# A change to a kernel

A Trainium2 kernel in raw Bass. Each change is traced through the code before it is run; then its result is given, and at the end why.

## The inputs

From the reference program:

~~~python
D_MODEL = 1024
BATCH = 1
SEQ = 256
DEPTH = 2
GRID_W = 64
CTX_LEN = 256
N_EVEN = (DEPTH + 1) // 2
N_ODD = DEPTH // 2
N_MOD = 6
FNET_GROUPS = 4
FNET_GROUP_DIM = 128
FNET_WIDTH = FNET_GROUPS * FNET_GROUP_DIM
NA_HEADS = 8
NA_HEAD_DIM = 64
NA_WIDTH = NA_HEADS * NA_HEAD_DIM
NA_KH_MAX = 8
NA_KW = 16
EVEN_IN_WIDTH = FNET_WIDTH + 3 * NA_WIDTH
EVEN_MIX_WIDTH = FNET_WIDTH + NA_WIDTH
GQA_Q_HEADS = 12
GQA_KV_HEADS = 3
GQA_HEAD_DIM = 64
GQA_Q_WIDTH = GQA_Q_HEADS * GQA_HEAD_DIM
GQA_KV_WIDTH = GQA_KV_HEADS * GQA_HEAD_DIM
Q_BLOCK = 128
ROPE_THETA = 10000.0
S5_GROUPS = 16
S5_GROUP_DIM = 16
S5_WIDTH = S5_GROUPS * S5_GROUP_DIM
S5_STATE = 64
S5_DT_MIN = 0.001
S5_DT_MAX = 0.1
ODD_IN_WIDTH = GQA_Q_WIDTH + 2 * GQA_KV_WIDTH + S5_WIDTH
ODD_MIX_WIDTH = GQA_Q_WIDTH + S5_WIDTH
D_FF_DENSE = 2816
N_EXPERTS = 8
TOP_K = 2
D_FF_EXPERT = 3584
EPS = 1e-6
NEG_INF = -1e30
kernel_name = 'hybrid_fourier_natten_gqa_s5_moe_dit'
~~~

The reference program's inputs, by name, type and shape:

~~~text
x: float32 [1, 256, 1024]
c: float32 [1, 1024]
ctx: float32 [1, 256, 1024]
c_ctx: float32 [1024]
ev_mod_w: float32 [1, 1024, 6144]
ev_mod_b: float32 [1, 6144]
ev_norm_mix: float32 [1, 1024]
ev_norm_ffn: float32 [1, 1024]
ev_w_in: float32 [1, 1024, 2048]
ev_q_gain: float32 [1, 64]
ev_k_gain: float32 [1, 64]
ev_rpb: float32 [1, 8, 15, 31]
ev_w_out: float32 [1, 1024, 1024]
ev_ffn_w1: float32 [1, 1024, 2816]
ev_ffn_w3: float32 [1, 1024, 2816]
ev_ffn_w2: float32 [1, 2816, 1024]
od_mod_w: float32 [1, 1024, 6144]
od_mod_b: float32 [1, 6144]
od_norm_mix: float32 [1, 1024]
od_norm_ffn: float32 [1, 1024]
od_w_in: float32 [1, 1024, 1408]
od_q_gain: float32 [1, 64]
od_k_gain: float32 [1, 64]
od_s5_a_re: float32 [1, 2, 16, 64]
od_s5_a_im: float32 [1, 2, 16, 64]
od_s5_log_step: float32 [1, 2, 16]
od_s5_b_re: float32 [1, 2, 16, 64, 16]
od_s5_b_im: float32 [1, 2, 16, 64, 16]
od_s5_c_re: float32 [1, 2, 16, 16, 64]
od_s5_c_im: float32 [1, 2, 16, 16, 64]
od_s5_d: float32 [1, 256]
od_s5_glu_w: float32 [1, 256, 256]
od_s5_glu_b: float32 [1, 256]
od_w_out: float32 [1, 1024, 1024]
od_router_w: float32 [1, 1024, 8]
od_router_b: float32 [1, 8]
od_exp_w1: float32 [1, 8, 1024, 3584]
od_exp_w3: float32 [1, 8, 1024, 3584]
od_exp_w2: float32 [1, 8, 3584, 1024]
~~~

## The kernel

This version passes the check below. Parts that the changes do not touch are left out, as marked.

~~~python
from contextlib import ExitStack
import numpy as np
import concourse.bass as bass
from concourse import mybir
F32 = mybir.dt.float32
F32R = mybir.dt.float32r
I32 = mybir.dt.int32
ALU = mybir.AluOpType
ACT = mybir.ActivationFunctionType
AX = mybir.AxisListType.X
P = 128
D = 1024
DC = D // P
SEQ = CTX = 256
GRID_W = 64
LAT_TILES, TILES = SEQ // P, (SEQ + CTX) // P
TOK = SEQ + CTX
HD = 64
# ... lines 19 to 22 left out
PAIRS = S5_GROUPS // 2
UNITS = 2 * PAIRS
FF = 2816
FC = FF // P
NE, FE = 8, 3584
# ... lines 28 to 52 left out
C_ID, C_REV, C_TRI, C_ONE, C_IOTA, C_MASK, C_COS, C_SIN = 0, 128, 256, 384, 512, 640, 704, 832
C_SEL, C_E16, C_ALL = 960, 962, 978
V_NORM, V_MODB, V_ARE, V_AIM, V_STEP, V_D, V_GLUB = 0, 32, 128, 144, 160, 176, 178
V_HEAD, V_RB, V_RW, V_ALL = 180, 436, 444, 508
# ... lines 57 to 59 left out
CHUNK, TAU = 8, 9
# ... lines 61 to 65 left out
def constants():
# ... lines 67 to 75 left out
    c[:, C_MASK:C_MASK + GRID_W] = np.where((k >= start) & (k < start + NA_KW), 0.0, -1e30)
# ... lines 77 to 96 left out
def build(nc, a, out):
    ctx = ExitStack()
    with ctx:
        def sb(name, shape, dt=F32):
            return ctx.enter_context(nc.sbuf_tensor(name, shape, dt))
        def sem(name):
            return ctx.enter_context(nc.semaphore(name))
        bank = [ctx.enter_context(nc.psum_tensor(f"bank{i}", [P, 512], F32)) for i in range(8)]
# ... lines 105 to 112 left out
        X = sb("X", [P, TILES, D])
        with ExitStack() as mixing:
            def mix(name, shape, dt=F32):
                return mixing.enter_context(nc.sbuf_tensor(name, shape, dt))
            S = mix("S", [P, 6656])
            HT = mix("HT", [P, 4096])
            B = mix("B", [P, FC * TOK])
        with ExitStack() as dense:
            def ffn(name, shape, dt=F32):
                return dense.enter_context(nc.sbuf_tensor(name, shape, dt))
            GF = ffn("GF", [P, 2, D])
# ... lines 124 to 127 left out
        with ExitStack() as moe:
            def exp(name, shape, dt=F32):
                return moe.enter_context(nc.sbuf_tensor(name, shape, dt))
# ... lines 131 to 140 stand in the diff
        mod = [sb(f"mod{i}", [P, 48, 2]) for i in range(2)]
        coef = sb("coef", [P, 4, DC, 2])
        ss = sb("ss", [P, TILES])
# ... lines 144 to 146 left out
        warm = sb("warm", [P, 1])
        rsum = sb("rsum", [P, 4])
        rinv = sb("rinv", [P, 4])
# ... lines 150 to 155 stand in the diff
        xn = B[:, 0:TILES * D].rearrange("p (t d) -> p t d", t=TILES)
        hn = B[:, 0:4 * TOK * 4].rearrange("p (n t c) -> p n t c", n=4, t=TILES)
        oT = B[:, 2048:2048 + DC * TOK].rearrange("p (c t) -> p c t", c=DC)
        G = S[:, 0:2 * D].rearrange("p (s d) -> p s d", s=2)
# ... lines 160 to 166 left out
        bias_raw = B[:, 8192:9216].rearrange("p (b n) -> p b n", b=2)
        prob = S[:, 1024:2560].rearrange("p (b n) -> p b n", b=3)
        pT = S[:, 2560:4608].rearrange("p (b h n) -> p b h n", b=2, h=2)
        s5v = sb("s5v", [P, 32, UNITS])
        flag = sb("flag", [P, 1], I32)
        qn = B[:, 0:1536].rearrange("p (t c) -> p t c", t=2)
        kn = B[:, 1536:3072].rearrange("p (t h b d) -> p t h b d", t=TILES, h=KVH, b=2)
        vn = B[:, 3072:3840].rearrange("p (t c) -> p t c", t=TILES)
        un = B[:, 3840:4864].rearrange("p (t c) -> p t c", t=TILES)
        oTo = B[:, 4864:6912].rearrange("p (c t) -> p c t", c=DC)
        gluw = B[:, 1536:2048].rearrange("p (k n) -> p k n", k=2)
# ... lines 178 to 188 left out
        prod = [S[:, 0:1152], B[:, 9216:10368]]
        rot0 = [B[:, 9216 + 1024 * c:10240 + 1024 * c].rearrange("p (u a) -> p u a", u=UNITS) for c in range(2)]
# ... lines 191 to 194 left out
        W_E = B[:, 6912:11008].rearrange("p (u c s) -> p u c s", u=UNITS, c=2)
        U = X[:, 2:4, :].rearrange("p b n -> p (b n)")[0:SEQ // 4, :].rearrange("p (b n) -> p b n", b=CHUNK)
        U2 = B[0:SEQ // 4, 4864:6912].rearrange("p (g m) -> p g m", g=S5_GROUPS)
# ... lines 198 to 211 left out
        def w_o(u, c, m, rows_):
            at = 576 * (u // 2) + 288 * c + 144 * (u % 2) + 16 * m
            return W_O[rows_, at:at + CHUNK * S5_DIM]
# ... lines 215 to 225 stand in the diff
        cond_landed, vec_landed, cst_landed, x_landed, dft_landed = (
            sem("cond_landed"), sem("vec_landed"), sem("cst_landed"), sem("x_landed"), sem("dft_landed"))
        dve_step, act_step, pool_step = sem("dve_step"), sem("act_step"), sem("pool_step")
        cond_ready, mod_psum, mod_row, mod_turned, mod_ready = (
            sem("cond_ready"), sem("mod_psum"), sem("mod_row"), sem("mod_turned"), sem("mod_ready"))
        coef_ready, square_sum, xn_ready, xn_turned, ht_act, ht_dve = (
            sem("coef_ready"), sem("square_sum"), sem("xn_ready"), sem("xn_turned"), sem("ht_act"), sem("ht_dve"))
        in_psum, in_copied, in_squared, in_summed, in_normed, head_ready = (
            sem("in_psum"), sem("in_copied"), sem("in_squared"), sem("in_summed"), sem("in_normed"), sem("head_ready"))
        qk_turned, qk_act, qk_dve = sem("qk_turned"), sem("qk_act"), sem("qk_dve")
        four_a, four_t, four_b, four_o = sem("four_a"), sem("four_t"), sem("four_b"), sem("four_o")
        bias_landed = [sem("bias0_landed"), sem("bias1_landed")]
        bias_ready, bias_used = sem("bias_ready"), sem("bias_used")
        scores = [sem("scores0"), sem("scores1")]
        row_max, exp_done, prob_ready, prob_turned, pt_ready, o_psum, o_ready = (
            sem("row_max"), sem("exp_done"), sem("prob_ready"), sem("prob_turned"),
            sem("pt_ready"), sem("o_psum"), sem("o_ready"))
        gate_psum, gate_ready = sem("gate_psum"), sem("gate_ready")
        res_psum, res_gated, res_done = sem("res_psum"), sem("res_gated"), sem("res_done")
        ffn_tail = sem("ffn_tail")
        up_silu, g_full, g_hi, g_lo = sem("up_silu"), sem("g_full"), sem("g_hi"), sem("g_lo")
        ht_hi, ht_lo = sem("ht_hi"), sem("ht_lo")
        mean_ready, root_ready = sem("mean_ready"), sem("root_ready")
        s5_rden, s5_raw = sem("s5_rden"), sem("s5_raw")
        prod_saved, rot_saved = [sem("prod0_saved"), sem("prod1_saved")], sem("rot_saved")
        wo_landed, wet_landed, rot_landed, u_saved, u_landed, lag_saved, t_landed = (
            sem("wo_landed"), sem("wet_landed"), sem("rot_landed"), sem("u_saved"), sem("u_landed"),
            sem("lag_saved"), sem("t_landed"))
        pad_ready, lag_psum, lag_ready, we_turned, we_act, we_dve, u_turned, ut_act, ut_dve = (
            sem("pad_ready"), sem("lag_psum"), sem("lag_ready"), sem("we_turned"), sem("we_act"), sem("we_dve"),
            sem("u_turned"), sem("ut_act"), sem("ut_dve"))
        u_act, u_dve = sem("u_act"), sem("u_dve")
        s5_e, s5_e_used, s5_prev, s5_y, y_turned, y5s_ready = (
            sem("s5_e"), sem("s5_e_used"), sem("s5_prev"), sem("s5_y"), sem("y_turned"), sem("y5s_ready"))
        y5_gelu, glu_landed, glu_psum, glu_sig, ssm_ready = (
            sem("y5_gelu"), sem("glu_landed"), sem("glu_psum"), sem("glu_sig"), sem("ssm_ready"))
        logits, top_gap, top_exp, sel_ready, ranks, flag_ready = (
            sem("logits"), sem("top_gap"), sem("top_exp"), sem("sel_ready"), sem("ranks"), sem("flag_ready"))
        pick_ready, pick_turned, gta_act, gta_dve = (
# ... lines 265 to 270 stand in the diff
        e_scatter, e_added, gte_ready = sem("e_scatter"), sem("e_added"), sem("gte_ready")
        final_ready, halves_reused = sem("final_ready"), sem("halves_reused")
        out_done = sem("out_done")
        block = ctx.enter_context(nc.Block())
# ... lines 275 to 307 left out
        def XN(q, t):
            if q == 1:
                return B[:, 6144 + D * t:6144 + D * (t + 1)]
            if q == 2 and t >= 2:
                return B[:, 8704 + D * (t - 2):8704 + D * (t - 1)]
            return xn[:, t, :]
# ... lines 314 to 330 left out
        (R_L, R_EQ, R_L2, R_C, R_O1, R_O2, R_SEL, R_GATE, R_POS, R_POS2, R_T) = range(11)
        @block.sync
        def _(sp):
# ... lines 334 to 374 left out
            def expert_half(e, n, u, wait):
                h = (2 * S_MOE + u) % HALVES
                if wait:
                    sp.wait_ge(unit_done, F_UNITS + E_UNITS * n + u - HALVES + 1)
                    sp.sem_inc(halves_reused, 1)
# ... lines 380 to 403 left out
        def _(pe):
# ... lines 405 to 540 left out
            def gate_row(q, x):
                layer, m, streams = GATES[q]
                s, half = divmod(x, 2)
                k = 2 * sum(GATES[i][2] for i in range(q)) + x
                if k >= 1:
                    pe.wait_ge(gate_ready, k)
# ... lines 547 to 553 left out
            def w_out(slot0, tiles, oTv, r0, gate):
                for b in range(2 * tiles):
                    t, half = divmod(b, 2)
                    if t == 0:
                        wait_slot(pe, slot0 + half)
# ... lines 559 to 569 left out
            def dense_swiglu(r0):
                for u, what in enumerate(F_ORDER):
# ... lines 572 to 588 left out
                    else:
# ... lines 590 to 592 left out
                        if kh == 0:
                            if d == 0 and q:
                                pe.wait_ge(res_gated, r0 + 8 * q - 4)
                            if d == 0 and q == 0:
                                pe.wait_ge(gate_ready, 8)
# ... lines 598 to 713 left out
            def s5_out(q):
# ... lines 715 to 717 left out
                half = slice(64 * (q % 2), 64 * (q % 2) + 64)
                for x in range(5):
                    for j in range(4):
# ... lines 721 to 724 left out
                        else:
                            d, c = divmod(x - 1, 2)
                            u = PAIRS * d + g // 2
                            mm = pe.matmul(o, Sp[half, c, u, :], w_o(u, c, 1 - d, half), start=False, stop=(x == 4))
                if q == 3:
                    mm.then_inc(s5_y, 1)
            def s5_turn():
                pe.wait_ge(y5_gelu, 1)
                for b in range(CHUNK):
                    for h in range(2):
                        mm = pe.matmul(bank[7][64 * h:64 * h + 64, 64 * b:64 * b + 64],
                                       gel[:, 64 * b:64 * b + 64],
                                       ident.rearrange("p (l h a) -> p l h a", l=2, h=2)[:, :, h, :],
# ... lines 738 to 779 left out
            tri, one = cst[:, C_TRI:C_TRI + P], cst[:, C_ONE:C_ONE + P]
            sel = s5v[:, R_SEL, :]
# ... lines 782 to 785 left out
            mm.then_inc(ranks, 1)
            def gather(e, scatters):
                pe.wait_ge(e_added, scatters)
                for h in range(2):
# ... lines 790 to 798 stand in the diff
                pe.wait_ge(heT_lo, W13_SLOTS * n + m + 1)
                for j in range(2):
                    mm = pe.transpose(bank[2 + m % 2][:, j * P:(j + 1) * P], he[:, m % 2, j * P:(j + 1) * P], ident)
                mm.then_inc(e_turned, 1)
            def expert(e, rnd):
                n = e + NE * rnd
                g = F_UNITS + E_UNITS * n
                pe.wait_ge(xe_lo, n + 1 + rnd)
                for u in range(E_UNITS):
# ... lines 808 to 822 left out
                    else:
                        v = u - 2 * W13_SLOTS
                        pe.wait_ge(heT_lo, 2 + W13_SLOTS * n + v + 1)
                        for k in range(2):
                            c = 2 * v + k
                            for h in range(2):
                                for x, (i, j) in enumerate(PASSES):
                                    mm = pe.matmul(bank[4 + h][:, :], heTr[:, i, c, :],
                                                   w[j][:, D * k + 512 * h:D * k + 512 * h + 512],
# ... lines 832 to 839 left out
            def scatter(i, gathers, h):
                if h == 0:
                    pe.wait_ge(gte_ready, i + 1)
                pe.wait_ge(y_lo, 2 * i + h + 1)
                for t in range(2):
# ... lines 845 to 849 left out
                    for j in range(2):
                        mm = pe.matmul(bank[6 + k % 2][:, :], gTe[:, t * P:(t + 1) * P],
                                       yer[:, j, h * 512:(h + 1) * 512], start=(j == 0), stop=(j == 1))
                    mm.then_inc(e_scatter, 1)
            def experts(rnd):
# ... lines 855 to 870 stand in the diff
                pe.wait_ge(gta_dve, 2 * (rnd + 1))
                pe.wait_ge(slot_gates_kept, rnd + 1)
                with pe.Fori(0, NE) as e:
                    expert(e, rnd)
                for h in range(2):
                    scatter(NE + (NE + 1) * rnd, NE + (NE + 1) * rnd, h)
# ... lines 877 to 882 left out
        def _(act):
            act.dma_start(cond, a["cond"]).then_inc(cond_landed, 16)
            act.dma_start(vec[:, :], a["vec"]).then_inc(vec_landed, 16)
            act.dma_start(cst[:, :], a["cst"]).then_inc(cst_landed, 16)
# ... lines 887 to 892 left out
            act.activation(silc, cond.rearrange("p (k s) -> p k s", s=32),
                           ACT.Silu).then_inc(cond_ready, 1)
# ... lines 895 to 914 left out
            def modulate(q):
                layer, sh, sc = NORMS[q][0:3]
                act.wait_ge(coef_ready, q + 1)
                for c in range(0, DC, 2):
# ... lines 919 to 922 left out
                    for s in range(NORMS[q][3] // 2):
                        ins = act.activation(dst[:, s * SEQ:(s + 1) * SEQ], bank[c % 4 + (4 if q == 1 else 0)][:, s * SEQ:(s + 1) * SEQ],
                                             ACT.Identity, bias=mod[layer][:, sh + c, s:s + 1],
                                             scale=coef[:, q, c, s:s + 1])
                    ins.then_inc(ht_act, 1)
                    for cc in (c, c + 1) if q == 1 else ():
                        act.wait_ge(ht_act if cc == c else ht_dve, (DC + cc) // 2 + 1)
                        act.activation(hTr[:, 0, cc, :], hf[:, cc % 4, :], ACT.Copy).then_inc(ht_hi, 1)
            squares(0)
            modulate(0)
            for j in range(16):
                n, t = divmod(j, 4)
                act.wait_ge(in_psum, j + 1)
                if n in (0, 3):
                    act.activation(hn[:, n, t, :], bank[4 + j % 4][:, :], ACT.Copy).then_inc(in_copied, 1)
# ... lines 938 to 942 left out
            for j in range(0, 8, 2):
                act.wait_ge(qk_turned, j + 1)
                act.activation(hT[:, j, :], bank[0][:, :], ACT.Copy).then_inc(qk_act, 1)
            for u in range(8):
# ... lines 947 to 949 left out
                act.activation(T1[:, u % 2, :], bank[4 + u % 2][:, :], ACT.Copy).then_inc(four_t, 1)
            def attention(steps, j0):
                n = len(steps)
                for r in range(n + 1):
# ... lines 954 to 962 left out
                    for h in range(2) if r else ():
# ... lines 964 to 969 left out
                        act.activation(pT[:, k % 2, h, 0:keys], bank[3 + i % 2][:, 0:keys], ACT.Copy).then_inc(pt_ready, 1)
                    if steps is ODD_STEPS:
                        s5_step(r)
            def s5_step(r):
                if r == 8:
                    act.wait_ge(s5_y, 1)
                    for h in range(2):
                        ins = act.activation(gel.rearrange("p (b q h n) -> p h q b n", b=CHUNK, q=2, h=2)[:, h, :, :, :],
                                             bank[6 + h][:, 0:256].rearrange("p (q b n) -> p q b n", q=2, b=CHUNK),
                                             ACT.Gelu_apprx_tanh)
                    ins.then_inc(y5_gelu, 1)
                if r == 9:
                    act.wait_ge(y_turned, 1)
                    for k in range(2):
                        ins = act.activation(y5s[:, k, :].rearrange("p (a b) -> p b a", b=CHUNK),
                                             bank[7][:, :].rearrange("p (b k a) -> p b k a", b=CHUNK, k=2)[:, :, k, :],
                                             ACT.Copy)
                    ins.then_inc(y5s_ready, 1)
                if r == 10:
                    act.wait_ge(glu_psum, 1)
                    for m in range(2):
                        ins = act.activation(y5[:, m, :], bank[6][:, m * SEQ:(m + 1) * SEQ], ACT.Sigmoid,
                                             bias=vec[:, V_GLUB + m:V_GLUB + m + 1])
                    ins.then_inc(glu_sig, 1)
            def gate_row(q, x):
                s, half = divmod(x, 2)
                k = 2 * sum(GATES[i][2] for i in range(q)) + x
                if q and x == 0:
                    act.wait_ge(res_gated, [0, 8, 8 + RES_FFN, 12 + RES_FFN][q])
                if q % 2 == 0 and x == 0:
                    act.wait_ge(prob_turned, 2 * len(EVEN_STEPS) + (2 * len(ODD_STEPS) if q else 0))
                act.wait_ge(gate_psum, k + 1)
                g = (G[:, s, :], GF[:, s, :], G[:, s, :], G2)[q]
                act.activation(g[:, half * 512:(half + 1) * 512], bank[7][:, :], ACT.Copy).then_inc(gate_ready, 1)
            attention(EVEN_STEPS, 0)
            for x in range(4):
                gate_row(0, x)
            def split(g, h):
                act.wait_ge(half_landed[h % HALVES], 16 * (h // HALVES + 1))
                if g >= HALVES:
                    act.wait_ge(unit_done, g - HALVES + 1)
                n = unit_width(g)
                act.activation(part(0, h, n), ring[:, h % HALVES, 0:n], ACT.Copy).then_inc(split_hi, 1)
# ... lines 1013 to 1019 left out
            for u, what in enumerate(F_ORDER):
# ... lines 1021 to 1025 left out
                if m == 0:
                    act.wait_ge(unit_done, u + 1)
                    for f in range(2):
                        if n:
                            act.wait_ge(g_full, 2 * n)
                        act.activation(sil[:, f, :], bank[f][:, :], ACT.Silu).then_inc(up_silu, 1)
                else:
                    for f in range(2):
                        act.wait_ge(g_full, 2 * n + f + 1)
                        act.activation(gTr[:, 0, (2 * n + f) % max(FG), :], gf[:, f, :], ACT.Copy).then_inc(g_hi, 1)
                if u < 4:
                    gate_row(1, u)
            act.activation(warm[:, 0:1], cst[:, C_ONE:C_ONE + 1], ACT.Sqrt)
            squares(2)
            modulate(2)
            for i, (n, t) in enumerate(IN_JOBS):
                act.wait_ge(in_psum, 16 + i + 1)
                ps = bank[4 + i % 4]
                if n == 0:
                    act.activation(un[:, t, :], ps[:, 0:256], ACT.Copy).then_inc(in_copied, 1)
# ... lines 1046 to 1050 left out
                if n == 3:
                    act.activation(vn[:, t, :], ps[:, 192:384], ACT.Copy).then_inc(in_copied, 1)
                root(hss[:, 0:w_ // HD])
            for k in range(1, 8, 2):
                act.wait_ge(we_turned, k + 1)
                act.activation(W_E[:, 2 * k:2 * k + 2, :, :].rearrange("p u c s -> p (u c s)"), bank[2 + k % 3][:, :],
                               ACT.Copy).then_inc(we_act, 1)
            act.wait_ge(u_landed, 16)
            act.activation(U2[:, 0:8, :].rearrange("p g (b n) -> p b g n", b=CHUNK),
                           U[:, :, 0:128].rearrange("p b (g n) -> p b g n", g=8), ACT.Copy).then_inc(u_act, 1)
            act.wait_ge(pad_ready, 1)
            for h in range(2):
                act.wait_ge(u_turned, h + 1)
                act.activation(UT[0][:, 8 * h:8 * h + 8, :].rearrange("p g a -> p (g a)"), bank[6 + h][:, :],
                               ACT.Copy).then_inc(ut_act, 1)
            for j in range(8, 14, 2):
                act.wait_ge(qk_turned, j + 1)
                jj = j - 8
                act.activation(HT[:, 512 * jj:512 * jj + 512], bank[0][:, :], ACT.Copy).then_inc(qk_act, 1)
            act.wait_ge(qk_turned, 14)
            act.dma_start(gluw, a["od_s5_glu_w"][0].rearrange("(k p) n -> p k n", p=P)).then_inc(glu_landed, 16)
            def split_unit(n, u):
# ... lines 1073 to 1075 left out
                act.activation(part(0, h), ring[:, h % HALVES, :], ACT.Copy).then_inc(split_hi, 1)
            attention(ODD_STEPS, ATTN_E)
            for x in range(2):
                gate_row(2, x)
            act.wait_ge(ssm_ready, 1)
            split_unit(0, 0)
# ... lines 1082 to 1087 stand in the diff
                gate_row(3, x)
            act.wait_ge(top_gap, 1)
            act.activation(s5v[:, R_T, 4:6], s5v[:, R_T, 2:4], ACT.Exp).then_inc(top_exp, 1)
            def tasks(n, u, rnd):
                g = F_UNITS + E_UNITS * n
# ... lines 1093 to 1099 stand in the diff
                    turned(n, W13_SLOTS - 1)
                if u == 2 * W13_SLOTS + GATHER_AT:
                    gathered(n + rnd + 1)
# ... lines 1103 to 1108 stand in the diff
            def gathered(i):
                act.wait_ge(e_gather, 2 * i + 1)
                for c in range(4):
                    ins = act.activation(xf[:, c, :], bank[6][:, c * P:(c + 1) * P], ACT.Identity,
                                         bias=mod[1][:, M_SH2 + c, 0:1], scale=coef[:, 3, c, 0:1])
                ins.then_inc(xf_act, 1)
                act.wait_ge(xf_act, i + 1)
                act.wait_ge(xf_dve, i + 1)
                act.activation(xer[:, 0, :, :], xf[:, :, :], ACT.Copy).then_inc(xe_hi, 1)
            def turned(n, m):
                act.wait_ge(e_turned, W13_SLOTS * n + m + 1)
                act.activation(heTr[:, 0, 2 * m:2 * m + 2, :], bank[2 + m % 2][:, 0:2 * P]
                               .rearrange("p (c s) -> p c s", c=2), ACT.Copy).then_inc(heT_hi, 1)
            def expert(n, rnd, last):
                act.activation(warm[:, 0:1], cst[:, C_ONE:C_ONE + 1], ACT.Silu)
# ... lines 1124 to 1131 left out
            def experts(rnd):
                if rnd:
                    act.wait_ge(e_scatter, 4 * (NE + 1))
                for g in range(0, 4, 2):
                    act.wait_ge(pick_turned, 4 * rnd + g + 1)
                    act.activation(gTall[:, 2 * g:2 * g + 2, :].rearrange("p e t -> p (e t)"), bank[2 + g][:, :],
                                   ACT.Copy).then_inc(gta_act, 1)
                gathered((NE + 1) * rnd)
                for u in range(AHEAD + 1) if rnd else ():
                    split_unit(NE * rnd, u)
                with act.Fori(0, NE - 1) as e:
                    expert(e + NE * rnd, rnd, False)
                expert(NE - 1 + NE * rnd, rnd, True)
# ... lines 1145 to 1150 left out
        def _(dve):
            steps = [0]
            def step(ins):
                steps[0] += 1
                ins.then_inc(dve_step, 1)
                dve.wait_ge(dve_step, steps[0])
# ... lines 1157 to 1170 left out
            def modulated(layer, lo, hi, norms):
# ... lines 1172 to 1187 left out
                if layer:
                    dve.sem_inc(mod_ready, 1)
# ... lines 1190 to 1200 left out
            def modulate(q):
                layer, sh = NORMS[q][0:2]
                for c in range(1, DC, 2):
# ... lines 1204 to 1207 left out
                    for s in range(NORMS[q][3] // 2):
                        ins = dve.tensor_scalar(dst[:, s * SEQ:(s + 1) * SEQ], bank[c % 4 + (4 if q == 1 else 0)][:, s * SEQ:(s + 1) * SEQ],
                                                coef[:, q, c, s:s + 1], mod[layer][:, sh + c, s:s + 1],
                                                ALU.mult, ALU.add)
                    ins.then_inc(ht_dve, 1)
                    for cc in (c - 1, c) if q == 1 else ():
                        dve.wait_ge(ht_hi, cc + 1)
                        dve.tensor_tensor(hTr[:, 1, cc, :], hf[:, cc % 4, :], hTr[:, 0, cc, :].bitcast(F32),
                                          ALU.subtract).then_inc(ht_lo, 1)
            def gated_sum(half_tiles, r0, banks, buf, gate, wait):
                for k, (half, t) in enumerate(half_tiles):
                    r = r0 + k
                    dve.wait_ge(gate_ready, wait + (2 * (t // 2) + half + 1 if buf is tmp else 0))
# ... lines 1221 to 1224 left out
                    dve.tensor_tensor(buf[:, r % 2, :], bank[banks[k]][:, :],
                                      gate[:, t // 2, half * 512:(half + 1) * 512], ALU.mult).then_inc(res_gated, 1)
# ... lines 1227 to 1231 left out
            dve.reciprocal(s5v[:, 1, :], s5v[:, 1, :]).then_inc(s5_rden, 1)
# ... lines 1233 to 1305 left out
            def split(g):
                h, n = 2 * S_FFN + g, unit_width(g)
                dve.wait_ge(split_hi, g + 1)
                dve.tensor_tensor(part(1, h, n), ring[:, h % HALVES, 0:n], part(0, h, n).bitcast(F32),
                                  ALU.subtract).then_inc(split_lo, 1)
# ... lines 1311 to 1323 left out
            for u, what in enumerate(F_ORDER):
                if u + AHEAD < F_UNITS:
                    split(u + AHEAD)
                if what[0] == "up" and what[2] == 1:
# ... lines 1328 to 1334 left out
                    for f in range(2):
                        c = (2 * n + f) % max(FG)
                        dve.wait_ge(g_hi, 2 * n + f + 1)
                        dve.tensor_tensor(gTr[:, 1, c, :], gf[:, f, :], gTr[:, 0, c, :].bitcast(F32),
                                          ALU.subtract).then_inc(g_lo, 1)
# ... lines 1340 to 1379 left out
            for h in range(2):
                zero_lag = lag[:, h, 112:128]
                ins = dve.scalar_tensor_tensor(out=zero_lag, in0=cst[:, C_E16:C_E16 + 16],
# ... lines 1383 to 1385 left out
            dve.sem_inc(lag_ready, 1)
# ... lines 1387 to 1390 left out
            def s5_step(r):
                d, x = divmod(r, 6)
                if d < 2:
# ... lines 1394 to 1399 left out
                    if x == 0:
# ... lines 1401 to 1407 left out
                        dve.sem_inc(s5_e_used, 1)
                    if x == 1:
                        dve.tensor_tensor(zz[0][:, of, :], zz[0][:, of, :], t0, ALU.add)
                        step(dve.tensor_tensor(zz[1][:, of, :], zz[1][:, of, :], t1, ALU.subtract))
                    if 1 <= x < 4:
                        for y in ((0, 1, 2), (3, 4, 5), (6, 7))[x - 1]:
                            u = PAIRS * d + y
                            r8 = s5v[:, S_R, u:u + 1].to_broadcast([P, 64])
                            for c in range(2):
                                ins = dve.tensor_tensor_scan(zz[c][:, u, :], r8, zz[c][:, u, :], 0.0, ALU.mult, ALU.add)
                        step(ins)
# ... lines 1419 to 1424 left out
                    if x == 5:
                        o = [Sp[:, c, of, :] if d == 0 else Sp[:, c, of, ::-1] for c in range(2)]
                        dve.tensor_tensor(o[0], b[0], b[1], ALU.subtract)
                        step(dve.tensor_tensor(o[1], b[2], b[3], ALU.add))
                        dve.sem_inc(s5_prev, 1)
# ... lines 1430 to 1433 left out
            def split_unit(n, u):
                h = 2 * S_MOE + u
                dve.wait_ge(split_hi, F_UNITS + E_UNITS * n + u + 1)
                dve.tensor_tensor(part(1, h), ring[:, h % HALVES, :], part(0, h).bitcast(F32),
                                  ALU.subtract).then_inc(split_lo, 1)
            halves2 = [(half, t) for t in range(2) for half in range(2)]
            gated_sum(halves2[:1], 8 + RES_FFN, [3], tmp, G, 8)
            split_unit(0, 0)
            gated_sum(halves2[1:2], 9 + RES_FFN, [4], tmp, G, 8)
            split_unit(0, 1)
            gated_sum(halves2[2:3], 10 + RES_FFN, [5], tmp, G, 8)
            normed_tile(3, 0)
            gated_sum(halves2[3:], 11 + RES_FFN, [6], tmp, G, 8)
            normed_tile(3, 1)
            modulate(3)
            def R(i):
                return s5v[:, i, :].rearrange("p (t e) -> p t e", t=2)
            def wide(x):
                return x.unsqueeze(2).to_broadcast([P, 2, NE])
            top = s5v[:, R_T, :]
            dve.wait_ge(logits, 1)
            step(dve.tensor_tensor(R(R_L), bank[2][:, 0:16].rearrange("p (t e) -> p t e", t=2),
                                   vec[:, V_RB:V_RB + 8].unsqueeze(1).to_broadcast([P, 2, NE]), ALU.add))
            step(dve.tensor_scalar(R(R_C), cst[:, C_IOTA:C_IOTA + 8].unsqueeze(1).to_broadcast([P, 2, NE]),
                                   -1.0, float(NE), ALU.mult, ALU.add))
# ... lines 1459 to 1465 left out
                    step(dve.scalar_tensor_tensor(out=R(R_L2), in0=R(hot), scalar=-3.0e38, in1=R(R_L),
                                                  op0=ALU.mult, op1=ALU.add))
            step(dve.tensor_tensor(R(R_SEL), R(R_O1), R(R_O2), ALU.add))
# ... lines 1469 to 1474 stand in the diff
            step(dve.tensor_tensor(top[:, 6:8], top[:, 0:2], top[:, 4:6], ALU.mult))
            dve.tensor_tensor(R(R_O1), R(R_O1), wide(top[:, 0:2]), ALU.mult)
            step(dve.tensor_tensor(R(R_O2), R(R_O2), wide(top[:, 6:8]), ALU.mult))
            step(dve.tensor_tensor(R(R_GATE), R(R_O1), R(R_O2), ALU.add))
            dve.wait_ge(ranks, 1)
            step(dve.tensor_copy(s5v[:, R_POS, :], bank[3][:, 0:16]))
            step(dve.tensor_scalar(s5v[:, R_POS2, :], bank[3][:, 0:16], -float(P), None, ALU.add))
            step(dve.tensor_reduce(top[:, 14:15], bank[3][:, 16:24], AX, ALU.max))
            dve.tensor_scalar(flag[:, :], top[:, 14:15], float(P), None, ALU.is_gt).then_inc(flag_ready, 1)
            def tasks(n, u, rnd):
                g = F_UNITS + E_UNITS * n
# ... lines 1486 to 1492 stand in the diff
                if u == 2 * W13_SLOTS:
                    turned(n, W13_SLOTS - 1)
                if u == 2 * W13_SLOTS + GATHER_AT:
                    gathered(n + rnd + 1)
                if u == E_UNITS - 1:
                    dve.wait_ge(slot_gate_ready, n + 1)
                    for h in range(2):
                        dve.wait_ge((y_hi0, y_hi1)[h], n + 1)
                        dve.scalar_tensor_tensor(out=yer[:, 1, h * 512:(h + 1) * 512], in0=bank[4 + h][:, :],
                                                 scalar=gate_slot, in1=yer[:, 0, h * 512:(h + 1) * 512].bitcast(F32),
                                                 op0=ALU.mult, op1=ALU.subtract).then_inc(y_lo, 1)
            def turned(n, m):
                dve.wait_ge(heT_hi, W13_SLOTS * n + m + 1)
                o = heTr[:, :, 2 * m:2 * m + 2, :].rearrange("p i c s -> p i (c s)")
                dve.tensor_tensor(o[:, 1], bank[2 + m % 2][:, 0:2 * P], o[:, 0].bitcast(F32),
                                  ALU.subtract).then_inc(heT_lo, 1)
            def gathered(i):
                dve.wait_ge(e_gather, 2 * i + 2)
                for c in range(4, 8):
                    ins = dve.tensor_scalar(xf[:, c, :], bank[7][:, (c - 4) * P:(c - 3) * P], coef[:, 3, c, 0:1],
                                            mod[1][:, M_SH2 + c, 0:1], ALU.mult, ALU.add)
                ins.then_inc(xf_dve, 1)
                dve.wait_ge(xe_hi, i + 1)
                dve.tensor_tensor(xer[:, 1, :, :], xf[:, :, :], xer[:, 0, :, :].bitcast(F32),
                                  ALU.subtract).then_inc(xe_lo, 1)
# ... lines 1518 to 1523 left out
            def expert(n, rnd, last):
# ... lines 1525 to 1530 left out
                    if u in SCATTER_AT:
                        scattered(n + rnd, SCATTER_AT.index(u))
                if not last:
# ... lines 1534 to 1550 stand in the diff
                dve.tensor_copy(gate_all, bank[1][:, 0:NE]).then_inc(slot_gates_kept, 1)
                for g in range(1, 4, 2):
                    dve.wait_ge(pick_turned, 4 * rnd + g + 1)
# ... lines 1554 to 1559 stand in the diff
                    expert(e + NE * rnd, rnd, False)
                expert(NE - 1 + NE * rnd, rnd, True)
                for h in range(2):
                    scattered(NE + (NE + 1) * rnd, h)
            dve.sem_inc(e_gated, 2)
            dve.sem_inc(heT_lo, 2)
            dve.sem_inc(e_added, 1)
            experts(0)
            crowded = dve.value_load(flag[0:1, 0:1], min_val=0, max_val=1)
            with dve.If(crowded > 0):
                experts(1)
            for t in range(2):
                for h in range(2):
                    x = acc[:, t, h * 512:(h + 1) * 512]
                    step(dve.tensor_tensor(x, x, G2[:, h * 512:(h + 1) * 512], ALU.mult))
                    o = X[:, t, h * 512:(h + 1) * 512]
                    dve.tensor_tensor(o, o, x, ALU.add).then_inc(final_ready, 1)
        @block.gpsimd
        def _(pool):
            steps = [0]
            def step(ins):
                steps[0] += 1
                ins.then_inc(pool_step, 1)
                pool.wait_ge(pool_step, steps[0])
            def residual(half_tiles, r0, buf):
                for k, (half, t) in enumerate(half_tiles):
                    r = r0 + k
                    pool.wait_ge(res_gated, r + 1)
                    x = X[:, t, half * 512:(half + 1) * 512]
                    pool.tensor_tensor(x, x, buf[:, r % 2, :], ALU.add).then_inc(res_done, 1)
            def cmul(o, x, y, t):
# ... lines 1591 to 1594 left out
                pool.tensor_tensor(o[0], t[0], t[1], ALU.subtract)
                step(pool.tensor_tensor(o[1], t[2], t[3], ALU.add))
            def V(i, n=1):
                return s5v[:, i:i + n, :].rearrange("p a u -> p (a u)")
# ... lines 1599 to 1729 left out
            pool.dma_start(scr_rot, B[:, 9216:11264]).then_inc(rot_saved, 16)
# ... lines 1731 to 1735 left out
            for d in range(2):
                for c in range(2):
                    for i in range(2):
                        src = (W_ET[64 * i:64 * i + 64, 2048 * d:2048 * d + 2048]
                               .rearrange("p (k c v s) -> p k c v s", k=4, c=2, v=2)[:, :, c, :, 112 - 112 * d:128 - 112 * d])
                        ins = pool.tensor_copy(pad[64 * i:64 * i + 64, c, PAIRS * d:PAIRS * d + PAIRS, 16 * i:16 * i + 16]
                                               .rearrange("p (k v) n -> p k v n", v=2), src)
            step(ins)
            pool.sem_inc(pad_ready, 1)
            for i, (n, t) in enumerate(IN_JOBS[4:]):
# ... lines 1746 to 1752 left out
                ins = pool.tensor_tensor(v, v, over_heads(vec[:, V_HEAD + hg * HD:V_HEAD + (hg + 1) * HD]), ALU.mult)
                if t < LAT_TILES:
# ... lines 1755 to 1761 left out
                    ins = pool.tensor_tensor(v, v, r, ALU.add)
                if n == 3:
                    step(ins)
                    ins = pool.tensor_copy(kn[:, t, :, 1, :], kn[:, t, :, 0, :])
                ins.then_inc(head_ready, 1)
            residual([(half, t) for t in range(2) for half in range(2)], 8 + RES_FFN, tmp)
            def experts(rnd):
# ... lines 1769 to 1771 left out
                if rnd:
                    pool.wait_ge(e_scatter, 4 * (NE + 1))
                pool.memset(gTe[:, :].bitcast(F32), 0.0).then_inc(gte_ready, 1)
                with pool.Fori(0, NE) as e:
# ... lines 1776 to 1779 left out
                    pool.wait_ge(y_lo, 2 * (n + rnd) + 2)
                    pool.tensor_copy(gate_slot, gate_all[:, bass.ds(e, 1)]).then_inc(slot_gate_ready, 1)
# ... lines 1782 to 1853 left out
~~~

## The check

Each version is built for the chip and then run in the instruction-level simulator with its race detector on. The run must end, and the outputs must be finite and agree with the reference within bounds. A version can fail by a data race, a semaphore race, a deadlock, NaN or inf, wrong values, a read of memory that it has not written, or a refusal by the build. The simulator fills memory that was never written with NaN and refuses most reads of bytes that still belong to an earlier tile.

## Change 1, to the kernel above

~~~diff
--- before.py
+++ after.py
@@ -131,10 +131,15 @@
             heTr = exp("heTr", [P, 2, EC, P], F32R)
             xer = exp("xer", [P, 2, DC, P], F32R)
             he = exp("he", [P, 2, 256])
-            sile = exp("sile", [P, 2, 256])
+            sile0 = exp("sile", [P, 256])
             gTe = exp("gTe", [P, SEQ], F32R)
-            exp("held_xn", [P, 256 + 6400])
+            exp("held_end", [P, 512])
+            xnlo = exp("xnlo", [P, 2, D], F32R)
+            pickr = exp("pickr", [P, NE + 1, 2, P], F32R)
+            exp("held_turned", [P, 2048])
             yer = exp("yer", [P, 2, D], F32R)
+            xnr = exp("xnr", [P, 2, D], F32R)
+            G2 = exp("G2", [P, D])
         sb("held", [P, 6656 + 4096 + FC * TOK])
         cst = sb("cst", [P, C_ALL])
         vec = sb("vec", [P, V_ALL])
@@ -150,6 +155,7 @@
         ident = cst[:, C_ID:C_ID + P]
         rev = cst[:, C_REV:C_REV + P]
         fold = cst[:, C_SEL:C_SEL + 2]
+        sile = [sile0[:, :], cst[:, C_MASK:C_MASK + 256]]
         cond = rows[:, 8 * D:8 * D + 32 * DC]
         silc = rows[:, 8 * D + 32 * DC:8 * D + 64 * DC].rearrange("p (k s) -> p k s", s=32)
         hT = HT[:, :].rearrange("p (c t) -> p c t", c=DC)
@@ -215,11 +221,9 @@
         def w_et(u, c):
             at = 512 * (u // 2) + 256 * c + 128 * (u % 2)
             return W_ET[:, at:at + 128]
-        pick = B[:, 2048:4352].rearrange("p (t e s) -> p t e s", t=2, e=NE + 1)
         gTall = B[:, 4352:6400].rearrange("p (e t) -> p e t", e=NE)
-        xf = B[:, 8448:9472].rearrange("p (c s) -> p c s", c=DC)
+        xf = B[:, 6400:7424].rearrange("p (c s) -> p c s", c=DC)
         gate_all, gate_slot = s5v[:, 11, 0:NE], rsum[:, 0:1]
-        G2 = B[:, 9472:10496]
         acc = X[:, 2:4, :]
         half_landed = [sem(f"half{i}_landed") for i in range(HALVES)]
         split_hi, split_lo, unit_done = sem("split_hi"), sem("split_lo"), sem("unit_done")
@@ -265,6 +269,7 @@
             sem("pick_ready"), sem("pick_turned"), sem("gta_act"), sem("gta_dve"))
         slot_gates, slot_gates_kept, slot_gate_ready = sem("slot_gates"), sem("slot_gates_kept"), sem("slot_gate_ready")
         y_hi0, y_hi1, y_lo = sem("y_hi0"), sem("y_hi1"), sem("y_lo")
+        xn_hi, xn_lo = sem("xn_hi"), sem("xn_lo")
         e_gather, xf_act, xf_dve, xe_hi, xe_lo, e_silu, e_gated, e_turned, heT_hi, heT_lo = (
             sem("e_gather"), sem("xf_act"), sem("xf_dve"), sem("xe_hi"), sem("xe_lo"), sem("e_silu"),
             sem("e_gated"), sem("e_turned"), sem("heT_hi"), sem("heT_lo"))
@@ -790,9 +795,11 @@
                     for j in range(4):
                         c = 4 * h + j
                         for t in range(2):
-                            mm = pe.matmul(bank[6 + h][:, j * P:(j + 1) * P], xn[:, t, c * P:(c + 1) * P],
-                                           pick[:, t, bass.ds(e, 1), :].rearrange("p o s -> p (o s)"),
-                                           start=(t == 0), stop=(t == 1))
+                            for i in range(2):
+                                x = (xnr, xnlo)[i][:, t, c * P:(c + 1) * P]
+                                mm = pe.matmul(bank[6 + h][:, j * P:(j + 1) * P], x,
+                                               pickr[:, bass.ds(e, 1), t, :].rearrange("p o s -> p (o s)"),
+                                               start=(t == 0 and i == 0), stop=(t == 1 and i == 1))
                     mm.then_inc(e_gather, 1)
             def turn_hidden(n, m):
                 pe.wait_ge(e_gated, 2 + W13_SLOTS * n + m + 1)
@@ -855,16 +862,18 @@
                 pe.wait_ge(pick_ready, rnd + 1)
                 if rnd == 0:
                     pe.wait_ge(gate_ready, 12)
+                    pe.wait_ge(xn_hi, 2)
+                    pe.wait_ge(xn_lo, 2)
                 gather(0, 4 * (NE + 1) * rnd + 1)
                 for g in range(4):
                     for j in range(2):
                         for t in range(2):
                             mm = pe.transpose(bank[2 + g][:, (2 * j + t) * P:(2 * j + t + 1) * P],
-                                              pick[:, t, 2 * g + j, :], ident)
+                                              pickr[:, 2 * g + j, t, :].bitcast(F32), ident)
                     mm.then_inc(pick_turned, 1)
                 for e in range(NE):
                     for t in range(2):
-                        mm = pe.matmul(bank[1][:, e:e + 1], pick[:, t, e, :], s5v[:, R_GATE, 8 * t + e:8 * t + e + 1],
+                        mm = pe.matmul(bank[1][:, e:e + 1], pickr[:, e, t, :].bitcast(F32), s5v[:, R_GATE, 8 * t + e:8 * t + e + 1],
                                        start=(t == 0), stop=(t == 1))
                 mm.then_inc(slot_gates, 1)
                 pe.wait_ge(gta_act, 2 * (rnd + 1))
@@ -1082,6 +1091,8 @@
             split_unit(0, 1)
             squares(3)
             modulate(3)
+            for t in range(2):
+                act.activation(xnr[:, t, :], xn[:, t, :], ACT.Copy).then_inc(xn_hi, 1)
             for u in range(2, AHEAD + 1):
                 split_unit(0, u)
             for x in range(2):
@@ -1093,7 +1104,7 @@
                 if u < 2 * W13_SLOTS and u % 2 == 1:
                     m = u // 2
                     act.wait_ge(unit_done, g + u + 1)
-                    act.activation(sile[:, m % 2, :], bank[m % 2][:, 0:256], ACT.Silu).then_inc(e_silu, 1)
+                    act.activation(sile[m % 2], bank[m % 2][:, 0:256], ACT.Silu).then_inc(e_silu, 1)
                     if m >= 1:
                         turned(n, m - 1)
                 if u == 2 * W13_SLOTS:
@@ -1103,6 +1114,7 @@
                 if u == E_UNITS - 1:
                     act.wait_ge(unit_done, g + E_UNITS)
                     act.wait_ge(slot_gate_ready, n + 1)
+                    act.wait_ge(xe_lo, n + rnd + 2)
                     for h in range(2):
                         act.activation(yer[:, 0, h * 512:(h + 1) * 512], bank[4 + h][:, :], ACT.Copy,
                                        scale=gate_slot).then_inc((y_hi0, y_hi1)[h], 1)
@@ -1469,6 +1481,10 @@
             dve.tensor_tensor(top[:, 2:4], top[:, 10:12], top[:, 8:10], ALU.subtract).then_inc(top_gap, 1)
             dve.sem_inc(sel_ready, 1)
             dve.memset(acc[:, :, :], 0.0)
+            for t in range(2):
+                dve.wait_ge(xn_hi, t + 1)
+                dve.tensor_tensor(xnlo[:, t, :], xn[:, t, :], xnr[:, t, :].bitcast(F32),
+                                  ALU.subtract).then_inc(xn_lo, 1)
             dve.wait_ge(top_exp, 1)
             step(dve.tensor_scalar(top[:, 0:2], top[:, 4:6], 1.0, None, ALU.add))
             step(dve.reciprocal(top[:, 0:2], top[:, 0:2]))
@@ -1486,7 +1502,7 @@
                 if u < 2 * W13_SLOTS and u % 2 == 1:
                     m = u // 2
                     dve.wait_ge(e_silu, W13_SLOTS * n + m + 1)
-                    dve.tensor_tensor(he[:, m % 2, :], sile[:, m % 2, :], bank[m % 2][:, 256:512],
+                    dve.tensor_tensor(he[:, m % 2, :], sile[m % 2], bank[m % 2][:, 256:512],
                                       ALU.mult).then_inc(e_gated, 1)
                     if m >= 1:
                         turned(n, m - 1)
@@ -1534,17 +1550,13 @@
                     split_unit(n + 1, AHEAD)
             def experts(rnd):
                 iota, rank = cst[:, C_IOTA:C_IOTA + P], (R_POS, R_POS2)[rnd]
-                if rnd:
-                    dve.sem_inc(y_lo, 2)
                 for e in range(NE):
                     for t in range(2):
                         c = 8 * t + e
-                        ins = dve.tensor_scalar(pick[:, t, e, :], iota, s5v[:, rank, c:c + 1],
+                        ins = dve.tensor_scalar(pickr[:, e, t, :], iota, s5v[:, rank, c:c + 1],
                                                 s5v[:, R_SEL, c:c + 1], ALU.is_equal, ALU.mult)
                 ins.then_inc(pick_ready, 1)
                 if rnd == 0:
-                    dve.memset(yer[:, :, :].bitcast(F32), 0.0).then_inc(y_lo, 2)
-                    dve.memset(pick[:, :, NE, :], 0.0)
                     for u in range(2, AHEAD + 1):
                         split_unit(0, u)
                 dve.wait_ge(slot_gates, rnd + 1)
@@ -1554,6 +1566,8 @@
                     dve.tensor_copy(gTall[:, 2 * g:2 * g + 2, :].rearrange("p e t -> p (e t)"),
                                     bank[2 + g][:, :]).then_inc(gta_dve, 1)
                 gathered((NE + 1) * rnd)
+                dve.wait_ge(xe_lo, (NE + 1) * rnd + 1)
+                dve.memset(yer[:, :, :].bitcast(F32), 0.0).then_inc(y_lo, 2)
                 for u in range(AHEAD + 1) if rnd else ():
                     split_unit(NE * rnd, u)
                 with dve.Fori(0, NE - 1) as e:
~~~

### Trace

1. The diff, hunk by hunk.
- Allocation: `sile` becomes `sile0 [P,256]`. `held_xn` becomes `held_end`, `xnlo`, `pickr`, `held_turned`. `xnr` and `G2` are now allocated after `yer`.
- `sile` becomes a list whose second buffer is `cst[:, 640:896]`.
- Views: the old `pick` and the old `G2` go, and `xf` moves to `B[:, 6400:7424]`.
- Semaphores `xn_hi` and `xn_lo` are added.
- `gather`: two matmuls (hi, lo) per `t`, on banks 6 and 7.
- PE `experts`: new waits, and `pickr` in the transposes (banks 2 to 5) and the gate matmuls (bank 1).
- ACT: `xnr` copies, `sile[m % 2]`, and an `xe_lo` wait before `yer`.
- DVE: the `xnlo` subtraction, the `sile` read, `pickr` writes, the `pick[NE]` memset removed, and the `yer` memset moved behind an `xe_lo` wait.

2. Addresses, in fp32 columns from the shared base. Mixing: S 0:6656, HT 6656:10752, B 10752:22016, since `FC * TOK` = 22·512 = 11264. The old moe list: `heTr` 2·28·128 = 7168, `xer` to 9216, `he` to 9728, `sile` to 10240, `gTe` to 10496, `held_xn` to 17152, `yer` to 19200. So `yer` was B[6400:8448]. That agrees with the old `xf` beginning at B[8448] and the old `G2` at B[9472:10496].

3. The new list: `he` ends at 9728, `sile0` at 9984, `gTe` at 10240, `held_end` at 10752. `xnlo` is 10752:12800 = B[0:2048], exactly over the first two tiles of `xn`. `pickr` is 9·2·128 = 2304 columns, B[2048:4352]. `held_turned` covers `gTall`, B[4352:6400]. `yer` stays at B[6400:8448]. `xnr` is B[8448:10496]. `G2` is 21248:22272, which is B[10496:11520].

4. Does `G2` fit in the held range? `sb("held", [P, 6656 + 4096 + FC * TOK])` reserves 22016 columns after the three stacks have closed, and `cst` is allocated next, at 22016. `G2` ends at 22272. Its columns 768:1024 are therefore `cst[:, 0:256]`, meaning `C_ID` (0:128) and `C_REV` (128:256). The excess is 1024 bytes per partition. The stacks return their space on exit, so allocation alone does not keep these apart.

5. When are those bytes written? ACT `gate_row(3, 1)` runs `act.activation(g[:, 512:1024], bank[7]...)` with `g = G2`. Columns 768:1024 land on `ident` and `rev`. This comes before the expert loop, and no printed line reloads `cst` afterwards. The values are finite modulation gates, not an identity.

6. Who reads `ident` after that? PE `experts(0)` has `pe.wait_ge(gate_ready, 12)`, which includes this write, then runs `pe.transpose(..., pickr[...].bitcast(F32), ident)` for `g` = 0 to 3. `turn_hidden` also runs `pe.transpose(..., he..., ident)` for every slot of every expert. The Trainium skill (TensorE: Matmul & The Clock Gate) gives a transpose as `out = in.T @ identity`. With gate rows in the place of the identity, `gTall` and `heTr` are wrong for all experts. These reads are ordered behind the write, so they yield wrong data on every schedule.

7. Could the overwrite also be a race? The transposes for `modulate(3)` read `ident` earlier on PE. ACT waits `gate_psum` before the copy. Whether PE issues the gate row after those transposes lies in left-out lines. The reads of step 6 do not depend on it.

8. `xnlo` over `xn`: the DVE reads `xn[:, t]` and writes the same addresses element for element, after `xn_hi >= t + 1`. ACT's copy of tile t has finished by then. ACT reaches that copy only after its own `modulate(3)`, and DVE after its own. PE waits `xn_hi` 2 and `xn_lo` 2 before `gather(0)`. This closes.

9. `pickr[:, NE]`: `tasks` still calls `gathered(n + rnd + 1)`, and the factor `NE + 1` says that nine gathers run per round, so slot 8 is read. The new loop writes e = 0 to 7 only. Is slot 8 NaN? It is B[4096:4352], which is `un[:, 1, :]`, written by ACT from bank data during the odd layer. It is raw SBUF with finite contents, and the ninth gather feeds no expert: the next round starts with `gathered(9)`, a fresh slot 0. It is harmless numerically.

10. `xf` (B[6400:7424]) lies over `yer[:, 0]`. In expert n, `gathered(n+rnd+1)` ends with `xe_lo` at n+rnd+2, and ACT waits exactly that before writing `yer`. At n=0, rnd=0 the value is 2, and at n=7 it is 9. At the start, DVE waits `xe_lo` 1, then memsets `yer` and adds 2 to `y_lo`; in round 1 it waits 10. The dummy scatter waits `y_lo` 2. The count per round remains 2 + 16 = 18, matching `2 * (n + rnd) + 2` on pool. This closes on the counts. Whether PE has finished the earlier scatter before `gather` lies partly in left-out lines.

11. `gather` flags: per column block the order is t0i0 start, t0i1, t1i0, t1i1 stop. Each block finishes before the next one starts in the bank, so a cleared bit costs no open sum. Both operands are F32R.

12. `sile[1]` = `cst[:, 640:896]` covers the mask, the cosine and part of the sine columns. Iota at 512:640 and `C_SEL` at 960 are untouched. Their attention and rope users precede the experts, through `ssm_ready` and the residual chain. Silu writes it before DVE reads it (`e_silu`), and reuse two slots later follows `unit_done`.

13. Weighing: the `G2` overrun in steps 3 to 6 is certain on every schedule and replaces `ident` before the expert transposes. Nothing there stops the run or makes NaN. A race on the same bytes is possible but not shown. The forecast is a completed run with finite outputs that miss the reference.

Verdict before the run: it gives wrong values (chance of passing: 14 in 100).

### Result

The version read memory that it had not written, or went out of bounds.

~~~text
RuntimeError: Attempt to read data for sbuf tensor cst (id: 33) accessed memory that's potentially conflicting with
  - G2 (line 130, 
~~~

## Trying a fix

Steps 4 to 6 found it: the message, cut after "line 130, ", names a read of `cst` (id 33) conflicting with `G2`, allocated through `exp`. Two 512-column halves fit, in `held_end` and after `xnr`. Step 9's unwritten `pickr` slot 8 needs its zeros back too.

~~~diff
--- before.py
+++ after.py
@@ -134,5 +134,5 @@
             sile0 = exp("sile", [P, 256])
             gTe = exp("gTe", [P, SEQ], F32R)
-            exp("held_end", [P, 512])
+            G2h1 = exp("G2h1", [P, 512])
             xnlo = exp("xnlo", [P, 2, D], F32R)
             pickr = exp("pickr", [P, NE + 1, 2, P], F32R)
@@ -140,5 +140,5 @@
             yer = exp("yer", [P, 2, D], F32R)
             xnr = exp("xnr", [P, 2, D], F32R)
-            G2 = exp("G2", [P, D])
+            G2 = [exp("G2h0", [P, 512]), G2h1]
         sb("held", [P, 6656 + 4096 + FC * TOK])
         cst = sb("cst", [P, C_ALL])
@@ -1009,6 +1009,7 @@
                     act.wait_ge(prob_turned, 2 * len(EVEN_STEPS) + (2 * len(ODD_STEPS) if q else 0))
                 act.wait_ge(gate_psum, k + 1)
-                g = (G[:, s, :], GF[:, s, :], G[:, s, :], G2)[q]
-                act.activation(g[:, half * 512:(half + 1) * 512], bank[7][:, :], ACT.Copy).then_inc(gate_ready, 1)
+                at = slice(half * 512, (half + 1) * 512)
+                g = (G[:, s, at], GF[:, s, at], G[:, s, at], G2[half][:, :])[q]
+                act.activation(g, bank[7][:, :], ACT.Copy).then_inc(gate_ready, 1)
             attention(EVEN_STEPS, 0)
             for x in range(4):
@@ -1097,6 +1098,7 @@
                 split_unit(0, u)
             for x in range(2):
+                if x:
+                    act.wait_ge(top_gap, 1)
                 gate_row(3, x)
-            act.wait_ge(top_gap, 1)
             act.activation(s5v[:, R_T, 4:6], s5v[:, R_T, 2:4], ACT.Exp).then_inc(top_exp, 1)
             def tasks(n, u, rnd):
@@ -1551,4 +1553,6 @@
             def experts(rnd):
                 iota, rank = cst[:, C_IOTA:C_IOTA + P], (R_POS, R_POS2)[rnd]
+                if rnd == 0:
+                    dve.memset(pickr[:, NE, :, :].bitcast(F32), 0.0)
                 for e in range(NE):
                     for t in range(2):
@@ -1586,5 +1590,5 @@
                 for h in range(2):
                     x = acc[:, t, h * 512:(h + 1) * 512]
-                    step(dve.tensor_tensor(x, x, G2[:, h * 512:(h + 1) * 512], ALU.mult))
+                    step(dve.tensor_tensor(x, x, G2[h][:, :], ALU.mult))
                     o = X[:, t, h * 512:(h + 1) * 512]
                     dve.tensor_tensor(o, o, x, ALU.add).then_inc(final_ready, 1)
~~~

The last tile now ends at column 21760, below `cst` at 22016. `G2h1` lies over `hT[:, 7, :]`, likely read for the logits, so its copy waits for `top_gap`; the first half does not, which lets the PE issue both gate rows before the logits without deadlock. The memset precedes `pick_ready`, so slot 8 is owned and zero. The risk left is an unprinted reader of these bytes, or an order of scatter and gather that `xf` over `yer` breaks. Chance of passing: 72 in 100.

The patched version passed the check.

The run confirms that the overrun was the fault; it was simulated, not run on a chip. The patch cures it: both halves of `G2` end inside the held range. The earlier `top_gap` wait guards a read guessed from left-out lines, so it may be more order than needed, and it gives up the freedom to make the second gate copy before `top_gap`.

## Why change 1 failed

The rule that decides is the check's: most reads of bytes that still belong to another tile are refused. The passing kernel had `G2` as `B[:, 9472:10496]`, inside the held range.

On a chip the values would be wrong too (not run): the code leaves gate values where `ident` stood, and the Trainium skill's TensorE page gives a transpose as `out = in.T @ identity`.

The trace in hindsight. Steps 3 to 6 found the overrun and the reader. Step 6 then ended with "so they yield wrong data on every schedule", and step 13 forecast "a completed run with finite outputs". Both assumed that the simulator lets the read through. `G2` and `cst` are separate allocations, so a read of `ident` after the write stops the run before any output is compared.

Step 9 made the same mistake. It called slot 8 "harmless numerically" because the bytes had been written as `un`, a view of `B`. The change removed the memset of that slot and no printed line writes it under the name `pickr`, while the ninth gather reads it. That is likely a second refusal (not run alone). The patched version does not have it: it adds `dve.memset(pickr[:, NE, :, :].bitcast(F32), 0.0)`. That the ninth gather feeds no expert bears on the values only.

To carry over. When buffers are re-laid by hand over a held range, add up each end against that range, and classify an overrun whose written bytes are next read, in order behind the write, through the neighbouring tensor as most likely a refused read under this check rather than as wrong values. Check also that every slot of a buffer that has become a tensor of its own is written through that tensor before its first read.
